# A change to a kernel

A Trainium2 kernel in raw Bass. Each change is traced through the code before it is run; then its result is given, and at the end why.

## The inputs

From the reference program:

~~~python
D_MODEL = 1024
BATCH = 1
SEQ = 2048
DEPTH = 1
DEC_BATCH = 8
DEC_SEQ = 8
PAST_LEN = 4096
PAGE_SIZE = 128
HEAD_DIM = 64
ATTN_WIDTH = D_MODEL // 2
N_HEADS = ATTN_WIDTH // HEAD_DIM
N_KV_HEADS = 2
Q_PER_KV = N_HEADS // N_KV_HEADS
KV_WIDTH = N_KV_HEADS * HEAD_DIM
N_IDX_HEADS = 4
IDX_DIM = 64
TOPK_MAX = 256
Q_BLOCK = 128
ROPE_THETA = 10000.0
SSM_WIDTH = D_MODEL - ATTN_WIDTH
SSM_GROUP = 16
N_SSM_GROUPS = SSM_WIDTH // SSM_GROUP
SSM_STATE = 64
DT_MIN = 1e-3
DT_MAX = 1e-1
D_FF = 4 * D_MODEL
RMS_EPS = 1e-6
NEG = -1e30
OFF_Q = 0
OFF_K = OFF_Q + ATTN_WIDTH
OFF_V = OFF_K + KV_WIDTH
OFF_QI = OFF_V + KV_WIDTH
OFF_KI = OFF_QI + N_IDX_HEADS * IDX_DIM
OFF_WI = OFF_KI + IDX_DIM
OFF_U = OFF_WI + N_IDX_HEADS
IN_WIDTH = OFF_U + SSM_WIDTH
kernel_name = 'hymba_dsa_s5_decoder_step'
~~~

The reference program's inputs, by name, type and shape:

~~~text
x_prompt: float32 [1, 2048, 1024]
x_sample: float32 [8, 8, 1024]
cache_k: float32 [1, 320, 128, 2, 64]
cache_v: float32 [1, 320, 128, 2, 64]
cache_kidx: float32 [1, 320, 128, 64]
state_ssm_re: float32 [1, 8, 32, 64]
state_ssm_im: float32 [1, 8, 32, 64]
page_table: int32 [8, 32]
norm_mix_pre: float32 [1, 1024]
w_in: float32 [1, 1024, 1604]
lambda_re: float32 [1, 32, 64]
lambda_im: float32 [1, 32, 64]
log_dt: float32 [1, 32]
b_re: float32 [1, 32, 64, 16]
b_im: float32 [1, 32, 64, 16]
c_re: float32 [1, 32, 16, 64]
c_im: float32 [1, 32, 16, 64]
d_skip: float32 [1, 512]
w_glu: float32 [1, 512, 512]
b_glu: float32 [1, 512]
w_out: float32 [1, 1024, 1024]
norm_mix_post: float32 [1, 1024]
norm_ffn_pre: float32 [1, 1024]
w_up: float32 [1, 1024, 4096]
w_down: float32 [1, 4096, 1024]
norm_ffn_post: float32 [1, 1024]
~~~

## The kernel

This version passes the check below. Parts that the changes do not touch are left out, as marked.

~~~python
from contextlib import ExitStack
import numpy as np
import concourse.bass as bass
from concourse import mybir
from concourse.alu_op_type import AluOpType as ALU
ACT = mybir.ActivationFunctionType
AX = mybir.AxisListType
F32 = mybir.dt.float32
F32R = mybir.dt.float32r
I32 = mybir.dt.int32
BF16 = mybir.dt.bfloat16
I8 = mybir.dt.int8
P = 128
D = 1024
KD = D // P
SEQ = 2048
NPT = SEQ // P
NT = NPT + 1
NTOK = NT * P
DECB, DECT = 8, 8
NS = DECB * DECT
PAST = 4096
PAGE = 128
NPAGE = PAST // PAGE
# ... lines 25 to 30 left out
G, GC, SS = 32, 16, 64
GP = G // 2
CH = 8
NCH = NTOK // CH
NCP = SEQ // CH
NCU = NCP + DECB
# ... lines 37 to 53 left out
def project_inputs(nc, A, ident, out_ok, stored, par):
    with ExitStack() as ctx:
        sb = lambda n, s, d=F32: ctx.enter_context(nc.sbuf_tensor(n + "_sb1", s, d))
        sem = lambda n: ctx.enter_context(nc.semaphore(n))
        R = {n: sb(n, s) for n, s in (("kiT", [P, NTOK]), ("V", [P, NT, P]), ("wi", [P, NT, NIH]))}
        w_raw = sb("w_raw", [P, 2, IN_W])
        w_hi = sb("w_hi", [P, KD, IN_W], F32R)
        w_lo = sb("w_lo", [P, KD, IN_W], F32R)
        gpre = sb("gpre", [P, KD])
        x_tok = sb("x_tok", [P, 2, D])
        x_sq = sb("x_sq", [P, D])
        xT = sb("xT", [P, 2, KD, P])
        xT_hi = sb("xT_hi", [P, 2, KD, P], F32R)
        xT_lo = sb("xT_lo", [P, 2, KD, P], F32R)
        cs = sb("cs", [P, 2, 2 * HD])
        ssum = sb("ssum", [P, NT])
        rstd = sb("rstd", [P, NT])
        mean_sq = sb("mean_sq", [P, NT])
        rms = sb("rms", [P, NT])
        newton_s = sb("newton_s", [P, 1])
        newton = newton_s[:]
        pr = w_raw
        qh, ql = sb("qh", [P, 2, 4, P], F32R), sb("ql", [P, 2, 4, P], F32R)
        kh, kl = sb("kh", [P, 2, P], F32R), sb("kl", [P, 2, P], F32R)
        q_s, k_s = sb("q_s", [P, 4, P]), sb("k_s", [P, P])
        qiT = sb("qiT", [P, 2, 2, P])
        t1 = sb("t1", [P, 10, HD])
        t2 = sb("t2", [P, 10, HD])
        t3 = sb("t3", [P, 5, HD])
        t4 = sb("t4", [P, 5, HD])
        qk = sb("qk", [P, 2, 10, HD])
        qi = sb("qi", [P, 2, 6, HD])
        pp = [ctx.enter_context(nc.psum_tensor(f"pp{j}", [P, 512], F32)) for j in range(4)]
        pt = [ctx.enter_context(nc.psum_tensor(f"pt{j}", [P, 4, P], F32)) for j in range(2)]
# ... lines 88 to 101 left out
        with nc.Block() as block:
# ... lines 103 to 119 left out
            def store_keys(sp, a, b):
                sp.wait_ge(te_ok, 4 * b)
                sp.wait_ge(copied, b)
                sp.dma_start(A["kiT_d"][:, a * P:b * P], R["kiT"][:, a * P:b * P]).then_inc(stored, 16)
                sp.dma_start(A["V_d"][:, a:b], R["V"][:, a:b]).then_inc(stored, 16)
# ... lines 125 to 130 left out
            def _(sp):
# ... lines 132 to 138 left out
                for t in range(2, NT):
                    sp.wait_ge(xlo_ok, t - 1)
                    sp.wait_ge(sum_ok, t - 1)
                    sp.wait_ge(ropeq, 4 * (t - 1))
                    sp.wait_ge(ropei, 5 * (t - 1))
                    load_tile(sp, t)
                    if t == 2:
# ... lines 146 to 154 stand in the diff
                store_tile(sp, NT - 1)
                store_keys(sp, NT - 3, NT)
                sp.wait_ge(te_ok, 4 * NT + 2)
                sp.dma_start(A["q_s_d"], q_s[:]).then_inc(stored, 16)
                sp.dma_start(A["kT_s_d"], k_s[:, 0:NS]).then_inc(stored, 16)
                sp.dma_start(A["wi_all_d"], R["wi"][:]).then_inc(stored, 16)
                sp.dma_start(A["wi_d"], R["wi"][0:NS, NPT, :]).then_inc(stored, 16)
                for i in range(2):
                    sp.wait_ge(out_ok[i], 144 * ((NT - i + 1) // 2))
                sp.dma_start(A["qi_s_d"], qi[0:NS, (NT - 1) % 2]).then_inc(stored, 16)
                sp.wait_ge(stored, 16 * 9)
            @block.scalar
            def _(act):
# ... lines 168 to 189 left out
                def keep_transposes(t):
# ... lines 191 to 198 left out
                    if t == NT - 1:
# ... lines 200 to 206 left out
                for t in range(NT):
                    if t + 1 < NT:
# ... lines 209 to 212 left out
                    if t == 4:
                        act.wait_ge(par.ld, 16 * len(par.NAMES))
                        act.activation(par.S(DT), par.tile["log_dt"][:], ACT.Exp).then_inc(dt_ok, 1)
                    elif t == 6:
                        act.wait_ge(angles_ok, 1)
                        act.activation(par.S(MAG), par.S(X), ACT.Exp).then_inc(trig_ok, 1)
                        act.activation(par.S(SIN), par.S(RS), ACT.Sin).then_inc(trig_ok, 1)
                        act.activation(par.S(COS), par.S(RC), ACT.Sin).then_inc(trig_ok, 1)
                keep_transposes(NT - 1)
            @block.vector
            def _(dve):
# ... lines 224 to 232 left out
                def turned_low(t):
# ... lines 234 to 236 left out
                    dve.wait_ge(te_ok, 4 * t + 1 if t < NT - 1 else 4 * t + 6)
# ... lines 238 to 241 left out
                S, lamr, lami = par.S, par.tile["lam_re"], par.tile["lam_im"]
                tt = lambda o, a, b, op: c.step(dve.tensor_tensor(o, a, b, op))
                ts = lambda o, a, s1, s2, o1, o2: c.step(dve.tensor_scalar(o, a, s1, s2, o1, o2))
                def angles():
                    dve.wait_ge(dt_ok, 1)
                    dve.wait_ge(par.ld, 16 * len(par.NAMES))
                    c.up(dve.tensor_tensor(S(X), lamr[:], S(DT), ALU.mult))
                    tt(S(TH), lami[:], S(DT), ALU.mult)
# ... lines 250 to 262 left out
                def coefficients():
# ... lines 264 to 267 left out
                    tt(S(Y_), lami[:], lami[:], ALU.mult)
                    c.up(dve.tensor_scalar(S(NAI), S(AI), -1.0, None, ALU.mult))
                    tt(S(X), S(X), S(Y_), ALU.add)
# ... lines 271 to 273 left out
                    tt(S(Y_), S(AI), lami[:], ALU.mult)
                    tt(S(X), S(X), S(Y_), ALU.add)
# ... lines 276 to 290 left out
                for t in range(NT):
                    if t + 1 < NT:
# ... lines 293 to 296 left out
                    cos = cs[:, s, None, 0:HD].to_broadcast([P, 10, HD])
                    sin = cs[:, s, None, HD:2 * HD].to_broadcast([P, 10, HD])
# ... lines 299 to 317 left out
                turned_low(NT - 1)
            @block.gpsimd
            def _(pool):
                for t in range(NT):
                    if t >= 4:
                        par.gather_keys(pool, range(5 * (t - 4), 5 * (t - 3)), par.keys_pool)
# ... lines 324 to 326 left out
                    cos = cs[:, s, None, 0:HD].to_broadcast([P, 5, HD])
                    sin = cs[:, s, None, HD:2 * HD].to_broadcast([P, 5, HD])
# ... lines 329 to 340 left out
            def _(pe):
# ... lines 342 to 363 left out
                def turn(t):
# ... lines 365 to 369 left out
                    for a in range(4):
                        mm = pe.transpose(pt[0][:, a, :], qk[:, s, 2 * a:2 * a + 2, :], ident[:])
                    mm.then_inc(tr_ok, 1)
                    pe.transpose(pt[1][:, 0, :], qk[:, s, 8:10, :], ident[:])
                    pe.wait_ge(ropei, 5 * t + 5)
                    for a in range(3):
                        mm = pe.transpose(pt[1][:, 1 + a, :], qi[:, s, 2 * a:2 * a + 2, :], ident[:])
                    mm.then_inc(tr_ok, 1)
                project_first()
                for t in range(NT):
# ... lines 380 to 383 left out
                turn(NT - 1)
        with nc.Block() as block:
            @block.gpsimd
            def _(pool):
                pool.sem_clear(range(min(s.num for s in spent), max(s.num for s in spent) + 1))
class Count:
    def __init__(self, eng, sem):
        self.eng, self.sem, self.n = eng, sem, 0
# ... lines 392 to 394 left out
    def wait(self):
        self.eng.wait_ge(self.sem, self.n)
# ... lines 397 to 399 left out
def complex_product(eng, c, o_r, o_i, a_r, a_i, b_r, b_i, x):
    c.up(eng.tensor_tensor(x[0], a_r, b_r, ALU.mult))
    c.up(eng.tensor_tensor(x[1], a_i, b_i, ALU.mult))
    c.up(eng.tensor_tensor(x[2], a_r, b_i, ALU.mult))
    c.up(eng.tensor_tensor(x[3], a_i, b_r, ALU.mult))
    c.wait()
    c.up(eng.tensor_tensor(o_r, x[0], x[1], ALU.subtract))
    c.up(eng.tensor_tensor(o_i, x[2], x[3], ALU.add))
# ... lines 408 to 421 stand in the diff
        A = self.A
        for n in numbers:
            if n == numbers[0]:
                eng.wait_ge(self.pages_ld, 16)
            b, p = divmod(n, NPAGE)
            part, q = divmod(p, NPAGE // 2)
            r = eng.value_load(self.pages[0:1, n:n + 1], min_val=0, max_val=A["kidxT_pages"].shape[0] - 1)
            eng.dma_start(A["kidx_d"][q // 4, HD * part:HD * part + HD, b, (q % 4) * PAGE:(q % 4 + 1) * PAGE],
                          A["kidxT_pages"][bass.ds(r, 1)].rearrange("o d t -> (o d) t")).then_inc(got, 16)
def state_space(nc, A, ident, fin_st, par):
    NSC = 2 * DECB
    CT, AT = (P, P, NSC), (0, P, 2 * P)
    NALL = 2 * P + NSC
    HG = GP // 2
    BT_END, W0_END, KT_END, Y = 32, 48, 56, 72
    with ExitStack() as ctx:
        sb = lambda n, s, d=F32: ctx.enter_context(nc.sbuf_tensor(n + "_sb2", s, d))
        sem = lambda n: ctx.enter_context(nc.semaphore(n))
# ... lines 440 to 453 stand in the diff
        Ur = [wf[:, 0:4096], wf[:, 4096:8192], T[:].rearrange("p k g n -> p (k g n)")]
        BA = mix[:, 0:4096]
        BTr, BTi = (mix[:, 4096 + 2048 * k:6144 + 2048 * k].rearrange("p (g n) -> p g n", g=GP) for k in range(2))
        BAr, BAi = (BA[:, 2048 * k:2048 * k + 2048].rearrange("p (g j c) -> p g j c", g=GP, c=GC) for k in range(2))
        tmp = BA.rearrange("p (b g n) -> p b g n", b=4, g=HG)
# ... lines 459 to 465 stand in the diff
        ba_ok, ca_ok, mt_zero, kt_ok, mt_ok = (sem(x) for x in ("ba_ok", "ca_ok", "mt_zero", "kt_ok", "mt_ok"))
        ur_ok, h_ok, y_st, fin_ok = (sem(x) for x in ("ur_ok", "h_ok", "y_st", "fin_ok"))
        dve_own, pool_own = sem("dve_own"), sem("pool_own")
        spent = [*u_ld, h0_ld, bank_full, bank_free, ba_ok, ca_ok, mt_zero, kt_ok, mt_ok, ur_ok, h_ok, y_st, fin_ok,
                 dve_own, pool_own]
# ... lines 471 to 476 stand in the diff
                    sp.dma_start(U[t][0:n], A["u_d"][AT[t] * CH:(AT[t] + n) * CH, :].rearrange("(n j) c -> n j c", j=CH)).then_inc(u_ld[t], 16)
                par.gather_keys(sp, range(par.AT[2], par.AT[3]), par.keys_sp)
                sp.wait_ge(kt_ok, 1)
                sp.wait_ge(mt_zero, 1)
                for j in range(CH):
                    sp.dma_start(MT[j * GC:(j + 1) * GC, :, j * GC:], KT[:, :, 0:(CH - j) * GC]).then_inc(mt_ok, 16)
                sp.wait_ge(mt_ok, 16 * CH)
# ... lines 484 to 502 stand in the diff
                c.up(pool.tensor_copy(CAr[:, :, 0, :], cr[:]))
                c.step(pool.tensor_scalar(CAi[:, :, 0, :], ci[:], -1.0, None, ALU.mult))
                bc = lambda i: sm[:, i, :, None].to_broadcast([P, GP, GC])
                for l in range(1, CH + 1):
                    complex_product(pool, c, CAr[:, :, l, :], CAi[:, :, l, :], CAr[:, :, l - 1, :], CAi[:, :, l - 1, :],
# ... lines 508 to 514 stand in the diff
                def empty(out, fn, func=ACT.Copy, **kw):
                    i = full[0]
                    full[0] += 1
                    act.wait_ge(bank_full, i + 1)
                    act.activation(out, fn(ps[i % 8]), func, **kw).then_inc(bank_free, 1)
                four = lambda n: lambda b: b[:, :].rearrange("p (g m) -> p g m", g=4)[:, :, 0:n]
                for t, n in enumerate(CT):
                    act.wait_ge(u_ld[t], 16)
                    act.activation(Ur[t][0:n].rearrange("p (g j c) -> p j g c", g=G, c=GC), U[t][0:n].rearrange("p j (g c) -> p j g c", c=GC),
                                   ACT.Copy).then_inc(ur_ok, 1)
                for t, n in enumerate(CT):
                    for q in range(8):
                        empty(u8[:, 4 * q:4 * q + 4, AT[t]:AT[t] + n], four(n))
# ... lines 528 to 530 left out
                for v in range(2):
                    for j in range(HG):
                        for k in range(2):
                            empty(w[:, v, k, j, :], lambda b: b[:, 0:NALL])
                    if v == 0:
                        for q in range(8):
                            empty(KT[:, of_bank(q), :], lambda b: b[0:GC, :].rearrange("p (g m) -> p g m", g=4))
                for g in range(G):
                    act.wait_ge(h_ok, g // (2 * HG) + 1)
                    empty(YT[:, g, :], lambda b: b[:, 0:NALL], ACT.Gelu_apprx_tanh)
            @block.vector
            def _(dve):
                c = Count(dve, dve_own)
                tt = lambda o, a, b, op: c.step(dve.tensor_tensor(o, a, b, op))
                ts = lambda o, a, s1, s2, o1, o2: c.step(dve.tensor_scalar(o, a, s1, s2, o1, o2))
                bc = lambda i: sm[:, i, :, None].to_broadcast([P, GP, GC])
                x16 = room(0, 1024, GC)
                complex_product(dve, c, BAr[:, :, CH - 1, :], BAi[:, :, CH - 1, :], br[:], bi[:], bc(CR), bc(CI), x16)
                for j in range(CH - 2, -1, -1):
                    complex_product(dve, c, BAr[:, :, j, :], BAi[:, :, j, :], BAr[:, :, j + 1, :], BAi[:, :, j + 1, :],
# ... lines 551 to 557 stand in the diff
                    c.up(dve.tensor_tensor(S(X), r, r, ALU.mult))
                    tt(S(Y_), i, i, ALU.mult)
                    tt(S(X), S(X), S(Y_), ALU.add)
                    ts(S(X), S(X), -0.5, 1.5, ALU.mult, ALU.add)
                    c.up(dve.tensor_tensor(r, r, S(X), ALU.mult))
                    tt(i, i, S(X), ALU.mult)
                for a, b in ((MAG, R8), (R8, R8), (R8, R8)):
                    tt(S(R8), S(a), S(a), ALU.mult)
# ... lines 566 to 574 left out
                while m < P:
                    if m > 1:
                        unit(Tr[:, :, m - 1], Ti[:, :, m - 1])
                    b_r, b_i = (z[:, :, m - 1:m].to_broadcast([P, GP, m]) for z in (Tr, Ti))
                    complex_product(dve, c, Tr[:, :, m:2 * m], Ti[:, :, m:2 * m], Tr[:, :, 0:m], Ti[:, :, 0:m], b_r, b_i, room(1, 0, m))
                    m *= 2
# ... lines 581 to 587 stand in the diff
                    dve.wait_ge(bank_free, Y if v else W0_END)
                    tr, ti = Tr[:, gs, :], Ti[:, gs, :]
                    c.up(dve.tensor_copy(fin_s[:, :, gs], w[:, v, :, :, 2 * P:2 * P + DECB]))
                    for t in range(2):
                        wr, wi = (w[:, v, k, :, AT[t]:AT[t] + P] for k in range(2))
# ... lines 593 to 601 left out
                        for k, (z, x) in enumerate(((wr, a), (wi, d))):
                            for g in range(HG):
                                first = 0.0 if t == 0 else H[:, k, HG * v + g, P:P + 1]
                                c.up(dve.tensor_tensor_scan(z[:, g, :], sm[:, R8, HG * v + g:HG * v + g + 1].to_broadcast([P, P]), x[:, g, :],
# ... lines 606 to 612 left out
                        if (v, t) == (0, 0):
                            dve.wait_ge(mt_ok, 16 * CH)
# ... lines 615 to 618 left out
                        h_r, h_i = (H[:, k, gs, AT[t] + 1:AT[t] + 1 + m] for k in range(2))
# ... lines 620 to 625 left out
                        c.up(dve.tensor_tensor(fin_p[:, 0, gs], a[:, :, m], b[:, :, m], ALU.subtract))
                        dve.tensor_tensor(fin_p[:, 1, gs], d[:, :, m], e[:, :, m], ALU.add).then_inc(fin_ok, 1)
                        dve.wait_ge(fin_ok, v + 1)
                b8 = lambda i: sm[:, i, :, None].to_broadcast([P, GP, DECB])
                h0r, h0i = (H[:, k, :, 2 * P:2 * P + DECB] for k in range(2))
                x, y = (flat(Ti)[:, GP * DECB * k:GP * DECB * (k + 1)].rearrange("p (g n) -> p g n", g=GP) for k in range(2))
                for k, (p, q, op) in enumerate(((DEN, W_, ALU.subtract), (W_, DEN, ALU.add))):
                    c.up(dve.tensor_tensor(x, h0r, b8(p), ALU.mult))
                    tt(y, h0i, b8(q), ALU.mult)
                    tt(x, x, y, op)
                    tt(fin_s[:, k], fin_s[:, k], x, ALU.add)
                dve.memset(sm[:, Y_, 0:1], 0.0).then_inc(fin_ok, 1)
            @block.tensor
            def _(pe):
                filled = [0]
                def bank():
                    i = filled[0]
                    filled[0] += 1
                    if i >= 8:
                        pe.wait_ge(bank_free, i - 7)
                    return ps[i % 8]
                for t, n in enumerate(CT):
                    pe.wait_ge(ur_ok, t + 1)
                    for q in range(8):
                        b = bank()
                        for g in range(4):
                            z = P * (4 * q + g)
                            mm = pe.transpose(b[:, g * P:g * P + n], Ur[t][0:n, z:z + P], ident[0:n, 0:n])
                        mm.then_inc(bank_full, 1)
                pe.wait_ge(ba_ok, 1)
                for BA in (BAr, BAi):
                    for q in range(4):
                        b = bank()
                        for g in range(4):
                            mm = pe.transpose(b[:, g * P:(g + 1) * P], BA[:, 4 * q + g].rearrange("p j c -> p (j c)"), ident[:])
                        mm.then_inc(bank_full, 1)
                pe.wait_ge(bank_free, BT_END)
                for v in range(2):
                    for j in range(HG * v, HG * v + HG):
                        for BT in (BTr, BTi):
                            b = bank()
                            for g in (2 * j, 2 * j + 1):
                                mm = pe.matmul(b[half(g), 0:NALL], BT[:, j, half(g)], u8[:, g, :], start=True, stop=True)
                            mm.then_inc(bank_full, 1)
                    if v == 0:
                        pe.wait_ge(ca_ok, 1)
                        for q in range(8):
                            b = bank()
                            for i, g in enumerate(range(*of_bank(q).indices(G))):
                                for k, (BA, CA) in enumerate(((BAr, CAr), (BAi, CAi))):
                                    mm = pe.matmul(b[0:GC, i * P:(i + 1) * P], BA[half(g), g // 2, CH - 1, :],
                                                   CA[half(g), g // 2, 0:CH, :], start=k == 0, stop=k == 1)
                            mm.then_inc(bank_full, 1)
                pe.wait_ge(mt_ok, 16 * CH)
                for q in range(G // 4):
                    out = []
                    for g in range(4 * q, 4 * q + 4):
                        out.append(bank()[:, 0:NALL])
                        pe.matmul(out[-1], MT[:, g, :], u8[:, g, :], start=True, stop=False)
                    pe.wait_ge(h_ok, q // 4 + 1)
                    for g in range(4 * q, 4 * q + 4):
                        o = out[g - 4 * q]
                        pe.matmul(o, CAr[half(g), g // 2, 1:CH + 1, :].rearrange("p l c -> p (l c)"), H[half(g), 0, g // 2, :], start=False, stop=False)
                        pe.matmul(o, CAi[half(g), g // 2, 1:CH + 1, :].rearrange("p l c -> p (l c)"), H[half(g), 1, g // 2, :],
                                  start=False, stop=True).then_inc(bank_full, 1)
        with nc.Block() as block:
# ... lines 692 to 698 stand in the diff
    nt = lambda g: 4 + (g == NG - 1)
    BITS, UPPER = 32, 19
    LOWER = BITS - UPPER
    CHOICE = 6
    TICKS = max(UPPER + 1, LOWER + CHOICE)
# ... lines 704 to 726 left out
    KC = 512
    PPC, NC, NK, NPAIR = KC // PAGE, PAST // KC, PAST + DECT, DECB // 2
    CUT = 2064
    def sample_units():
        out = [(("SQ",), 1.0)] + [(("SI", c), 2.0) for c in range(NC + 2)]
        out += [(("SF", n), 3.0) for n in range(BITS + 1)] + [(("SC", n), 3.0) for n in range(CHOICE)]
# ... lines 733 to 736 left out
    BLOCKS = ((0, 64), (64, 64), (128, 64), (192, 64), (256, 2 * DECB))
    N_GATE = 4 * len(BLOCKS)
    SAMPLE = ("SQ", "SI", "SF", "SC", "SS", "SE", "SV", "SO", "GL")
    def feed_units(g):
        T = nt(g)
        out = [(("W", g, 0, i), 5.4) for i in range(T)]
        at = [(2 * i, ("W", g, 1, i), 5.4) for i in range(T)] + [(2 * i + 12, ("N", g, i), 2.0) for i in range(T)]
        at += [(2 * i + 3 + k, ("M", g, i, k), 0.8) for i in range(T) for k in range(9)]
        out += [(u, c) for _, u, c in sorted(at, key=lambda x: (x[0], x[1][0] != "W", x[1][2]))]
# ... lines 746 to 749 left out
        at = [(2 * q, ("D", g, ND - 1, q), 2.7) for q in range(T)]
        at += [(min(2 * i + 3, 2 * T - 1) + k if k < 4 else max(2 * i + 7, 2 * T + i), ("E", g, i, k), 0.8) for i in range(T) for k in range(5)]
        return out + [(u, c) for _, u, c in sorted(at, key=lambda x: (x[0], x[1][0] != "D", x[1][2]))]
    def merge(main, side):
        whole, share = sum(c for _, c in main), sum(c for _, c in side) * 1.04
# ... lines 755 to 762 left out
        return out + [u for u, _ in side[i:]]
    samples, first_side = sample_units(), select_units(0) + attend_units(0)
    plan = [u for u, _ in first_side[:2]] + [("SQ",)] + [u for u, _ in first_side[2:14]]
    for u in merge(first_side[14:], samples[1:]):
        plan += [u] + [("GL", u[1] - 1)] * (u[0] == "SF" and 1 <= u[1] <= N_GATE)
# ... lines 768 to 771 left out
    plan += [u for u, _ in ended + feed_units(NG - 1)] + [("Z",)]
    place = {u: n for n, u in enumerate(plan)}
    for g in range(1, NG):
        assert place["A", g, n_bank(g) + 5] < place["D", g - 1, ND - 2, 0]
# ... lines 776 to 778 left out
    before = {u: None for u in feed}
# ... lines 780 to 782 left out
    for g in range(NG):
# ... lines 784 to 786 left out
        else:
            at = [("D", g - 1, ND - 2, 2), ("D", g - 1, ND - 2, 3), ("D", g - 1, ND - 1, 0), ("D", g - 1, ND - 1, 1)]
            for k in range(8):
                splits_at[at[k // 2]].append(("wo", g, 0, k))
# ... lines 791 to 915 left out
    x2_d = nc.dram_tensor("x2_d", (NT, P, D), F32).ap()
    m_d = nc.dram_tensor("m_d", (NPT, P, SEQ), BF16).ap()
    with ExitStack() as ctx:
        KB = 1024
        SIDE = 44 * KB + 256
        MAIN = 128 * KB
        KS = ctx.enter_context(nc.sbuf_tensor("KS_sb", [P, NKV, SEQ], F32R))
        R = {n: ctx.enter_context(nc.sbuf_tensor(n + "_sb", s, F32)) for n, s in (
            ("kT_s", [P, NS]), ("kiT", [P, NTOK]), ("V", [P, NPT, P]), ("wi", [P, NT, NIH]))}
        base = nc.sbuf_base
        base += -base % 64
        ctx.enter_context(nc.sbuf_tensor("arena", [P, (SIDE + MAIN + 2048 + 64) // 4], F32))
        at = [base]
        def place_at(n, s, d=F32, size=-1):
            t = nc.alloc_sbuf_tensor_at(n + "_b", s, d, offset=at[0])
            n = size if size >= 0 else int(np.prod(s[1:])) * (2 if d == BF16 else 4)
            at[0] += n + -n % 32
            return t
# ... lines 934 to 943 left out
        assert at[0] <= base + MAIN
        ssum, mean, root, rs = (place_at(n, [P, n_stat]) for n in ("ssum", "mean", "root", "rs"))
        newton = place_at("newton", [P, 8])
        side = at[0] + (-at[0] % 64)
        at[0] = side
# ... lines 949 to 955 left out
        end_s = at[0]
        at[0] = side
# ... lines 958 to 967 left out
        end_a = at[0]
        at[0] = side
        XS = [place_at(f"xs_{n}", [P, KD, NS], F32R) for n in ("hi", "lo")]
        HS = place_at("hs", [P, 8, P], F32R)
        FS = place_at("fs", [P, 2, KD, P], F32R)
        hrs = place_at("hrs", [P, 2, NS])
# ... lines 974 to 983 stand in the diff
        zb, sob, wglu = place_at("zb", [P, 2, 4, CH, 64]), place_at("sob", [P, 2, 4, 64, CH]), place_at("wglu", [P, 4, 512])
        gate, bglu = place_at("gate", [P, 2, 512]), place_at("bglu", [P, 4])
        assert at[0] <= base + 56 * KB
        at[0] = after_kv
# ... lines 988 to 994 left out
        qiS = place_at("qiS", [P, DECB, NIH, DECT])
        wcol, sel, wsel = place_at("wcol", [P, 2]), place_at("sel", [P, 2, NS]), place_at("wsel", [P, 2, NS])
        newmask = place_at("newmask", [NS, DECT])
        spt = place_at("spt", [1, DECB * NPAGE], I32)
        q16, qz = place_at("q16", [P, 4, P]), place_at("qz", [P, DECB, NKV, QPK, DECT])
        rep32, rep = place_at("rep32", [NS, DECB, NS]), place_at("rep", [NS, DECB, NS], BF16)
        vn = place_at("vn", [DECT, DECB, P])
        smx, snmx, srsum, srinv = place_at("smx", [P, NC + 2]), place_at("snmx", [P, 1]), place_at("srsum", [P, 1]), place_at("srinv", [P, 1])
        o2, aTs = place_at("o2", [P, 2, HD]), place_at("aTs", [P, 4, P])
        assert at[0] <= base + MAIN, at[0] - base
# ... lines 1005 to 1038 left out
        sem = lambda n: ctx.enter_context(nc.semaphore(n + "_b"))
        pst = lambda n, s: ctx.enter_context(nc.psum_tensor(n, s, F32))
# ... lines 1041 to 1045 left out
        raw_ld, wo_ld = [sem(f"raw_ld{i}_") for i in range(4)], [sem(f"wo_ld{i}_") for i in range(8)]
# ... lines 1047 to 1053 left out
        x2_st, y_st = [sem(f"x2_st{i}_") for i in range(5)], [sem(f"y_st{i}_") for i in range(5)]
        qi_ld, mask_st = [sem("qi_ld0_"), sem("qi_ld1_")], [sem("mask_st0_"), sem("mask_st1_")]
        s_full, s_free, comb_ok, causal_ok, trial_ok, count_ok, mask_ok, own = (
            sem(x) for x in ("s_full", "s_free", "comb_ok", "causal_ok", "trial_ok", "count_ok", "mask_ok", "own"))
        q_ld, m_ld = [sem("q_ld0_"), sem("q_ld1_")], [sem("m_ld0_"), sem("m_ld1_")]
# ... lines 1059 to 1065 stand in the diff
        smask_ok = sem("smask_ok")
        st_full, st_free, sv_ok, so2_ok, aTs_ok, aTs_st = (sem(x) for x in ("st_full", "st_free", "sv_ok", "so2_ok", "aTs_ok", "aTs_st"))
        ki_ld, kv_res = sem("ki_ld"), sem("kv_res")
        z_ld, gl_ld, gl_full, gate_ok, so_ok, so_st = (
            [sem("z_ld0_"), sem("z_ld1_")], *(sem(x) for x in ("gl_ld", "gl_full", "gate_ok", "so_ok")), [sem("so_st0_"), sem("so_st1_")])
        wait = lambda eng, s, v: eng.wait_ge(s, v) if v > 0 else None
        def summed(eng, key):
            if sum_by[key] == "dve":
                eng.wait_ge(free_dve, freed_by[bank_no[key]][1])
            elif key[2] == 0:
                eng.wait_ge(free_act, freed_by[bank_no[key]][1])
            else:
                eng.wait_ge(add_pool, add_no[key])
        def load_index_keys(sp, c):
            sp.dma_start(kic[:, c % 3], A["kidx_d"][c]).then_inc(kic_ld[c % 3], 16)
        def load_pages(eng, i, b):
            r, c = divmod(i, NC)
            for p in range(PPC):
                n = (2 * r + b) * NPAGE + c * PPC + p
                page = eng.value_load(spt[0:1, n:n + 1], min_val=0, max_val=A["kv_pages"].shape[0] - 1)
                eng.dma_start(kv[:, i % SLOTS, b, p], A["kv_pages"][bass.ds(page, 1)].rearrange("o p k c -> (o p) k c")
                              ).then_inc(kv_ld[b][i % SLOTS], 16)
        def sample_loads(eng, b, u):
            if u == ("SI", 3) and b == 0:
                eng.wait_ge(sc_ready, 3)
                load_index_keys(eng, 3)
            elif u == ("SF", 0):
                eng.wait_ge(spt_ld, 16)
                eng.wait_ge(wt_full, NC + 1)
                load_pages(eng, 0, b)
            elif u[0] == "SF" and N_GATE + 2 <= u[1] < N_GATE + 8:
                for i in range(2):
                    eng.wait_ge(so_st[i], 64 * ((len(BLOCKS) + 1 - i) // 2))
                load_pages(eng, u[1] - N_GATE - 1, b)
            elif u[0] == "SC" and u[1] == CHOICE - 1:
                eng.wait_ge(smask_ok, 1)
                for i in (7, 8):
                    load_pages(eng, i, b)
            elif u[0] == "SV":
                r, c = u[1:]
                i = r * NC + c - 3 + SLOTS
                if 0 <= c - 3 < NC and i < NPAIR * NC:
                    eng.wait_ge(sv_ok, (NC + 1) * r + c - 2)
                    load_pages(eng, i, b)
        with nc.Block() as block:
            @block.sync
            def _(sp):
# ... lines 1113 to 1139 left out
                def feed_part(u):
# ... lines 1141 to 1177 left out
                    if kind == "E" and u[3] == 4:
# ... lines 1179 to 1182 left out
                        sp.dma_start(dst, src).then_inc(y_st[i], 16)
# ... lines 1184 to 1227 left out
                def attend_step(s, j):
# ... lines 1229 to 1233 left out
                        if (h, b) == (QPK, 0) and t % 4 < 3:
                            load_query(t + 1, 0)
                        if (h, b) == (0, 0) and t % 4:
                            load_query(t, 1)
                    if tile_at(s, j - 5) is not None:
# ... lines 1239 to 1245 stand in the diff
                sp.dma_start(newmask[:], A["newmask"]).then_inc(ss_ld, 16)
                for b in range(DECB):
# ... lines 1248 to 1254 stand in the diff
                sp.dma_start(rep32[:], A["rep"]).then_inc(ss_ld, 16)
                sp.dma_start(vn[:], A["v_s"].rearrange("(b t) c -> t b c", t=DECT)).then_inc(ss_ld, 16)
                def load_keys():
                    for kv in range(NKV):
                        own_half, other = slice(HD * kv, HD * kv + HD), slice(HD - HD * kv, 2 * HD - HD * kv)
# ... lines 1260 to 1263 left out
                def load_outputs(i):
# ... lines 1265 to 1267 left out
                    for f in range(4):
                        sp.dma_start(zb[:, i % 2, f, :, 0:n], A["z_d"][f, :, :, n0:n0 + n]).then_inc(z_ld[i % 2], 16)
                def store_gated(k):
                    i, f = divmod(k, 4)
                    n0, n = BLOCKS[i]
                    t = -(-n * CH // P)
                    sp.wait_ge(so_ok, k + 1)
                    sp.dma_start(A["so_d"][4 * i:4 * i + t, :, f, :].rearrange("s p q -> p s q"),
                                 sob[:, i % 2, f, 0:n, :].rearrange("p n l -> p (n l)").rearrange("p (s q) -> p s q", q=P)).then_inc(so_st[i % 2], 16)
                for u in plan:
                    if u[0] in SAMPLE:
                        if u == ("SF", N_GATE + 1):
# ... lines 1280 to 1288 stand in the diff
                            load_outputs(0)
                            load_outputs(1)
                        elif u[0] == "GL":
                            if u[1] >= 2:
# ... lines 1293 to 1310 left out
                    elif u[0] == "Z":
                        for i in range(5):
                            sp.wait_ge(y_st[i], 16 * (NG if i < 4 else 1))
# ... lines 1314 to 1316 left out
            def _(pe):
# ... lines 1318 to 1334 left out
                def turn_x(g, i):
                    pe.wait_ge(xn_ok, tile0(g) + i + 1)
                    for b in range(2):
                        x = bank(("N", g, i, b))
                        for a in range(4):
                            mm = pe.transpose(x[:, a * P:(a + 1) * P], acc(i)[:, (4 * b + a) * P:(4 * b + a + 1) * P], ident[:])
# ... lines 1341 to 1397 left out
                def turn_prob(t, h, b):
# ... lines 1399 to 1401 left out
                    for k in range(4 * b, min(4 * b + 4, t + 1)):
                        mm = pe.transpose(x[:, (k - 4 * b) * P:(k - 4 * b + 1) * P], prob[:, n % 2, k * P:(k + 1) * P], ident[:])
# ... lines 1404 to 1428 left out
                def sample_index(c):
                    rows = slice(HD * (c % 2), HD * (c % 2) + HD)
                    if c <= NC:
                        m = KC if c < NC else DECT
                        pe.wait_ge(qiS_ok, 1)
                        if c < NC:
                            pe.wait_ge(kic_ld[(c // 2) % 3], 16 * (c // 6 + 1))
# ... lines 1436 to 1451 left out
                def sample_scores(r, c):
# ... lines 1453 to 1456 left out
                    if c < NC:
                        for b in range(2):
                            pe.wait_ge(kv_ld[b][i % SLOTS], 16 * PPC * (i // SLOTS + 1))
# ... lines 1460 to 1512 left out
                def sample_part(u):
# ... lines 1514 to 1526 left out
                    elif u[0] == "SO" and u[2] == 1:
                        pe.wait_ge(so2_ok, 8 * (u[1] + 1))
                        pe.transpose(ring[0][:, 0:P], o2[:].rearrange("p k d -> p (k d)"), ident[:]).then_inc(st_full, 1)
# ... lines 1530 to 1548 left out
            def _(act):
# ... lines 1550 to 1571 left out
                def behind(u):
# ... lines 1573 to 1575 left out
                    if kind == "W":
                        g, h, i = u[1:]
                        act.wait_ge(ring_full, full_at(u))
                        wait(act, y_st[i], 16 * g if i < 4 else 0)
# ... lines 1580 to 1736 left out
            def _(pool):
# ... lines 1738 to 1795 left out
                def sample_part(u):
                    sample_loads(pool, 1, u)
                    if u[0] == "GL":
# ... lines 1799 to 1803 left out
                        pool.tensor_tensor(sob[:, i % 2, f, 0:n, :].rearrange("p n l -> p l n"), zb[:, i % 2, f, :, 0:n],
                                           gate[:, k % 2, 0:n * CH].rearrange("p (l n) -> p l n", l=CH), ALU.mult).then_inc(so_ok, 1)
                    if u == ("SI", NC):
                        pool.memset(qz[:], 0.0).then_inc(sprep, 1)
                        pool.memset(aTs[:], 0.0).then_inc(sprep, 1)
                        pool.wait_ge(ss_ld, 16 * (5 + DECB))
# ... lines 1810 to 1829 left out
            def _(dve):
# ... lines 1831 to 1978 left out
                def output(t):
# ... lines 1980 to 1984 left out
                    dve.tensor_tensor(o[:, t % 2], po[:], rinv[:, :, None].to_broadcast([P, NH, HD]), ALU.mult).then_inc(o_ok, 1)
# ... lines 1986 to 2056 left out
                def sample_part(u):
                    if u[0] == "SQ":
                        dve.wait_ge(ss_ld, 16 * (5 + DECB))
                        for k in range(2):
                            dve.tensor_scalar(wsel[:, k, :], sel[:, k, :], wcol[:, k:k + 1], None, ALU.mult).then_inc(wsel_ok, 1)
                    elif u[0] == "SI" and 0 <= u[1] - 1 <= NC:
                        w = u[1] - 1
                        m = KC if w < NC else DECT
                        at_ = ((w % 2) * NC // 2 + w // 2) * KC if w < NC else PAST
# ... lines 2066 to 2070 left out
                    elif u[0] == "SF":
# ... lines 2072 to 2074 left out
                    elif u[0] == "SS" and 0 <= u[2] - 1 <= NC:
                        r, k = u[1], u[2] - 1
                        n, m = (NC + 1) * r + k, KC if k < NC else DECT
# ... lines 2078 to 2080 left out
                        dve.tensor_scalar(sprob[:, k * KC:k * KC + m], ring[n % 2][:, 0:m], 1.0, -3e38, ALU.mult, ALU.max,
# ... lines 2082 to 2105 left out
def hybrid_layer(nc, A):
    A = dict(A)
    A["u_d"] = nc.dram_tensor("u_d", (NTOK, G * GC), F32).ap()
    for n in ("qh_d", "ql_d"):
        A[n] = nc.dram_tensor(n, (NT, P, 4, P), F32).ap()
    for n in ("kh_d", "kl_d"):
        A[n] = nc.dram_tensor(n, (P, NTOK), F32).ap()
    A["q_s_d"] = nc.dram_tensor("q_s_d", (P, 4, P), F32).ap()
    A["kT_s_d"] = nc.dram_tensor("kT_s_d", (P, NS), F32).ap()
    qi_d = nc.dram_tensor("qi_d", (NT, P, 2 * P), F32).ap()
    A["wi_d"] = nc.dram_tensor("wi_d", (NS, NIH), F32).ap()
    A["a_d"] = nc.dram_tensor("a_d", (NT, P, 4, P), F32).ap()
    A["so_d"] = nc.dram_tensor("so_d", (NT, P, 4, P), F32).ap()
    A["kidx_d"] = nc.dram_tensor("kidx_d", (PAST // 1024, P, DECB, 512), F32).ap()
    for n, shape in (("kiT", (P, NTOK)), ("V", (P, NT, P)), ("wi_all", (P, NT, NIH))):
        A[n + "_d"] = nc.dram_tensor(n + "_d", shape, F32).ap()
    A["z_d"] = nc.dram_tensor("z_d", (4, P, CH, NCP + 2 * DECB), F32).ap()
    A["qi_s_d"] = nc.dram_tensor("qi_s_d", (NS, NIH + 2, HD), F32).ap()
    with ExitStack() as ctx:
        ident = ctx.enter_context(nc.sbuf_tensor("ident_sb", [P, P], F32))
        ident_ld, stored, fin_st, *out_ok = (ctx.enter_context(nc.semaphore(n)) for n in ("ident_ld", "stored", "fin_st", "out_ok0", "out_ok1"))
        with nc.Block() as block:
            @block.sync
            def _(sp):
                sp.dma_start(ident[:], A["ident"]).then_inc(ident_ld, 16)
                sp.wait_ge(ident_ld, 16)
        with ExitStack() as room:
            par = Parameters(nc, A, ctx, room)
# ... lines 2134 to 2140 stand in the diff
def _layout(a):
    f = np.float32
    by_state = lambda z: z.reshape(GP, 2, SS, *z.shape[2:]).transpose(1, 2, 0, *range(3, z.ndim + 1)).reshape(P, GP, *z.shape[2:])
    x = np.concatenate([a["x_prompt"].reshape(-1, D), a["x_sample"].reshape(-1, D), np.zeros((NTOK - SEQ - NS, D), f)])
    w = a["w_in"][0]
# ... lines 2146 to 2150 left out
    for n, k in (("h0_re", "state_ssm_re"), ("h0_im", "state_ssm_im")):
        h0[n] = np.zeros((P, GP, 16), f)
        h0[n][:, :, :DECB] = by_state(a[k][0].transpose(1, 2, 0))
    sel = np.zeros((4, NIH, DECT, 2, DECB, DECT), f)
    rep = np.zeros((DECB, DECT, DECB, NH, DECT), f)
    for b in range(DECB):
# ... lines 2157 to 2160 left out
    return {
        "ident": np.eye(P, dtype=f), "x_all": x, "xT_all": x.reshape(NT, P, KD, P).transpose(0, 3, 2, 1),
# ... lines 2163 to 2168 left out
        "d_skip": a["d_skip"][0].reshape(G, GC).T, "b_glu": a["b_glu"][0].reshape(4, P).T,
        "w_glu": a["w_glu"][0].reshape(4, P, G * GC).transpose(1, 0, 2), **h0,
# ... lines 2171 to 2174 left out
        "sel": sel.reshape(P, 2, NS), "rep": rep.reshape(NS, DECB, NS), "newmask": np.tile(newmask, (DECB, 1)),
# ... lines 2176 to 2181 left out
def kernel(**inputs):
# ... lines 2183 to 2190 left out
    by_group = lambda z: z.reshape(2, SS, GP, *z.shape[2:]).transpose(2, 0, 1, *range(3, z.ndim + 1)).reshape(G, SS, *z.shape[2:])
    return (r["y_p"].reshape(1, SEQ, D), r["y_s"].reshape(DECB, DECT, D),
            r["k_p"].reshape(1, 1, SEQ, NKV, HD), r["v_p"].reshape(1, 1, SEQ, NKV, HD), r["ki_p"].reshape(1, 1, SEQ, HD),
            by_group(r["hp_re"])[None, None], by_group(r["hp_im"])[None, None],
            r["k_s"].reshape(1, DECB, DECT, NKV, HD), r["v_s"].reshape(1, DECB, DECT, NKV, HD),
            r["ki_s"].reshape(1, DECB, DECT, HD),
            by_group(r["hs_re"]).transpose(2, 0, 1)[None], by_group(r["hs_im"]).transpose(2, 0, 1)[None])
~~~

## The check

Each version is built for the chip and then run in the instruction-level simulator with its race detector on. The run must end, and the outputs must be finite and agree with the reference within bounds. A version can fail by a data race, a semaphore race, a deadlock, NaN or inf, wrong values, a read of memory that it has not written, or a refusal by the build. The simulator fills memory that was never written with NaN and refuses most reads of bytes that still belong to an earlier tile.

## Change 1, to the kernel above

~~~diff
--- before.py
+++ after.py
@@ -146,9 +146,9 @@
                         for name in par.NAMES:
                             sp.dma_start(par.tile[name][:], A[name]).then_inc(par.ld, 16)
                         sp.dma_start(par.pages[:], A["page_table"]).then_inc(par.pages_ld, 16)
+                    if t >= 4:
+                        par.gather_keys(sp, range(par.AT[1] + 4 * (t - 4), par.AT[1] + 4 * (t - 3)), par.keys_sp)
                     store_tile(sp, t - 2)
-                    if t >= 4:
-                        par.gather_keys(sp, range(par.AT[1] + 2 * (t - 4), par.AT[1] + 2 * (t - 3)), par.keys_sp)
                     if t == NT - 2:
                         store_keys(sp, 0, NT - 3)
                 store_tile(sp, NT - 2)
@@ -408,14 +408,15 @@
     c.wait()
 class Parameters:
     NAMES = ("lam_re", "lam_im", "log_dt", "b_re", "b_im", "c_re", "c_im", "d_skip")
-    AT = (0, 5 * (NT - 4), 7 * (NT - 4), 7 * (NT - 4) + 28, 176, DECB * NPAGE)
+    AT = (0, 5 * (NT - 4), 9 * (NT - 4), 9 * (NT - 4) + 28, 186, DECB * NPAGE)
     def __init__(self, nc, A, ctx, room):
         sb = lambda n, s, d=F32: room.enter_context(nc.sbuf_tensor(n + "_par", s, d))
         shapes = ([P, GP],) * 3 + ([P, GP, GC],) * 4 + ([GC, G],)
         self.A, self.tile = A, {n: sb(n, s) for n, s in zip(self.NAMES, shapes)}
         self.sm, self.pages = sb("sm", [P, 21, GP]), sb("pages", [1, DECB * NPAGE], I32)
-        self.ld, self.pages_ld, self.keys_sp, self.keys_pool = (
-            ctx.enter_context(nc.semaphore(n)) for n in ("par_ld", "pages_ld", "keys_sp", "keys_pool"))
+        self.ld, self.pages_ld, self.keys_sp, self.keys_pool, self.z_pool, *self.kic_ld = (
+            ctx.enter_context(nc.semaphore(n)) for n in ("par_ld", "pages_ld", "keys_sp", "keys_pool", "z_pool", "kic_ld0", "kic_ld1", "kic_ld2"))
+        self.kic_at = None
     def S(self, i):
         return self.sm[:, i, :]
     def gather_keys(self, eng, numbers, got):
@@ -440,14 +441,19 @@
         br, bi, cr, ci, dsk = (par.tile[n] for n in ("b_re", "b_im", "c_re", "c_im", "d_skip"))
         T = sb("T", [P, 2, GP, P])
         Tr, Ti = T[:, 0], T[:, 1]
+        CAr = sb("CAr", [P, GP, CH + 1, GC])
+        fin_p, fin_s = sb("fin_p", [P, 2, GP]), sb("fin_s", [P, 2, GP, DECB])
+        eyed = sb("eyed", [GC, G, GC])
+        par.kic_at = nc.sbuf_base + -nc.sbuf_base % 64
+        sb("mix_room", [P, (4 * CH * NALL * 4 + 64) // 4])
+        mix = nc.alloc_sbuf_tensor_at("mix_sb2", [P, 4 * CH * NALL], F32, offset=par.kic_at)
+        kic = nc.alloc_sbuf_tensor_at("kic_sb2", [P, 2, DECB, 512], F32, offset=par.kic_at)
         MT = sb("MT", [P, G, CH * GC])
-        CAr, CAi = sb("CAr", [P, GP, CH + 1, GC]), sb("CAi", [P, GP, CH + 1, GC])
-        mix = sb("mix", [P, 4 * CH * NALL])
+        CAi = sb("CAi", [P, GP, CH + 1, GC])
         u8 = sb("u8", [P, G, NALL])
         w = sb("w", [P, 2, 2, HG, NALL])
         H = sb("H", [P, 2, GP, NALL])
         sm, S = par.sm, par.S
-        fin_p, fin_s = sb("fin_p", [P, 2, GP]), sb("fin_s", [P, 2, GP, DECB])
         flat = lambda z: z.rearrange("p g n -> p (g n)")
         wf = w[:].rearrange("p a b g n -> p (a b g n)")
         U = [z.rearrange("p (j c) -> p j c", j=CH) for z in (flat(MT[:]), flat(H[:, 1])[:, 0:4096], mix[:, 4096:8192])]
@@ -459,7 +465,6 @@
         YT = w[:].rearrange("p a b g n -> p (a b g) n")
         KT = flat(H[:, 0])[0:GC, 0:G * P].rearrange("p (g m) -> p g m", g=G)
         room = lambda k, a, m: [flat(H[:, k])[:, a + GP * m * i:a + GP * m * (i + 1)].rearrange("p (g n) -> p g n", g=GP) for i in range(4)]
-        eyed = mix[0:GC, 8192:8192 + G * GC].rearrange("p (g c) -> p g c", g=G)
         ps = [ctx.enter_context(nc.psum_tensor(f"ps{j}", [P, 512], F32)) for j in range(8)]
         u_ld, h0_ld = [sem("u_ld0"), sem("u_ld1"), sem("u_ld2")], sem("h0_ld")
         bank_full, bank_free = sem("bank_full"), sem("bank_free")
@@ -471,6 +476,10 @@
         half = lambda g: slice((g % 2) * SS, (g % 2) * SS + SS)
         of_bank = lambda q: slice(8 * (q % 4) + q // 4, 8 * (q % 4) + 8, 2)
         with nc.Block() as block:
+            def store_outputs(eng, f, stored):
+                eng.wait_ge(bank_free, Y + 8 * f + 8)
+                for l in range(CH):
+                    eng.dma_start(A["z_d"][f, :, l, :].rearrange("(q c) n -> c q n", c=GC), YT[GC * l:GC * l + GC, 8 * f:8 * f + 8, :]).then_inc(stored, 16)
             @block.sync
             def _(sp):
                 for t, n in enumerate(CT):
@@ -484,19 +493,21 @@
                 for k, name in ((0, "h0_re"), (1, "h0_im")):
                     sp.dma_start(H[:, k, :, 2 * P:NALL], A[name]).then_inc(h0_ld, 16)
                 par.gather_keys(sp, range(par.AT[3], par.AT[4]), par.keys_sp)
-                sp.wait_ge(fin_ok, 2)
-                for f in range(4):
-                    sp.wait_ge(bank_free, Y + 8 * f + 8)
-                    for l in range(CH):
-                        sp.dma_start(A["z_d"][f, :, l, :].rearrange("(q c) n -> c q n", c=GC), YT[GC * l:GC * l + GC, 8 * f:8 * f + 8, :]).then_inc(y_st, 16)
+                for f in range(3):
+                    if f == 2:
+                        sp.wait_ge(fin_ok, 2)
+                        sp.wait_ge(par.keys_sp, 16 * (par.AT[4] - par.AT[1]))
+                        sp.wait_ge(par.keys_pool, 16 * (par.AT[1] + par.AT[5] - par.AT[4]))
+                        for c in range(2):
+                            sp.dma_start(kic[:, c], A["kidx_d"][c]).then_inc(par.kic_ld[c], 16)
+                    store_outputs(sp, f, y_st)
                 sp.wait_ge(fin_ok, 3)
                 for k, name in ((0, "hp_re"), (1, "hp_im")):
                     sp.dma_start(A[name], fin_p[:, k]).then_inc(fin_st, 16)
                 for k, name in ((0, "hs_re"), (1, "hs_im")):
                     sp.dma_start(A[name], fin_s[:, k]).then_inc(fin_st, 16)
                 sp.wait_ge(fin_st, 64)
-                sp.wait_ge(y_st, 16 * 4 * CH)
-                sp.wait_ge(par.keys_sp, 16 * (par.AT[4] - par.AT[1]))
+                sp.wait_ge(y_st, 16 * 3 * CH)
             @block.gpsimd
             def _(pool):
                 c = Count(pool, pool_own)
@@ -508,7 +519,8 @@
                                     bc(AR), bc(NAI), room(0, 0, GC))
                 pool.memset(sm[:, TH, 0:1], 0.0).then_inc(ca_ok, 1)
                 par.gather_keys(pool, range(par.AT[4], par.AT[5]), par.keys_pool)
-                pool.wait_ge(par.keys_pool, 16 * (par.AT[1] + par.AT[5] - par.AT[4]))
+                store_outputs(pool, 3, par.z_pool)
+                pool.wait_ge(par.z_pool, 16 * CH)
             @block.scalar
             def _(act):
                 full = [0]
@@ -551,7 +563,7 @@
                                     bc(AR), bc(AI), x16)
                 dve.memset(sm[:, Y_, 0:1], 0.0).then_inc(ba_ok, 1)
                 dve.wait_ge(ba_ok, 1)
-                tt(eyed, ident[0:GC, None, 0:GC].to_broadcast([GC, G, GC]), dsk[:, :, None].to_broadcast([GC, G, GC]), ALU.mult)
+                tt(eyed[:], ident[0:GC, None, 0:GC].to_broadcast([GC, G, GC]), dsk[:, :, None].to_broadcast([GC, G, GC]), ALU.mult)
                 dve.wait_ge(ur_ok, 1)
                 dve.memset(MT[:], 0.0).then_inc(mt_zero, 1)
                 def unit(r, i):
@@ -581,7 +593,7 @@
                 c.up(dve.tensor_tensor(S(DEN), S(R8), S(PR), ALU.mult))
                 tt(S(W_), S(R8), S(PI_), ALU.mult)
                 dve.wait_ge(bank_free, KT_END)
-                dve.tensor_tensor(KT[:, :, 0:GC], KT[:, :, 0:GC], eyed, ALU.add).then_inc(kt_ok, 1)
+                dve.tensor_tensor(KT[:, :, 0:GC], KT[:, :, 0:GC], eyed[:], ALU.add).then_inc(kt_ok, 1)
                 a, b, d, e = (tmp[:, k] for k in range(4))
                 for v in range(2):
                     gs = slice(HG * v, HG * v + HG)
@@ -692,7 +704,7 @@
             @block.gpsimd
             def _(pool):
                 pool.sem_clear(range(min(s.num for s in spent), max(s.num for s in spent) + 1))
-def blend(nc, A, ident):
+def blend(nc, A, ident, par):
     NG, NU, KQ = 4, DFF // P, 2
     ND = NU // KQ
     RING = 3
@@ -974,10 +986,12 @@
         accs = place_at("accs", [P, D])
         assert max(end_s, end_a, at[0]) <= base + SIDE + MAIN + 2048, (end_s - base, end_a - base, at[0] - base)
         SLOTS = 9
-        at[0] = base
+        assert base <= par.kic_at
+        at[0] = par.kic_at
         kic = place_at("kic", [P, 3, DECB, KC])
         rl = place_at("rl", [P, 4, KC])
         sjunk_a, sjunk = place_at("sjunk_a", [NS, CUT], BF16), place_at("sjunk", [NS, NK], BF16)
+        assert at[0] <= base + 8 * KB * SLOTS
         at[0] = base
         kv = place_at("kv", [P, SLOTS, 2, PPC, 2, P])
         after_kv, at[0] = at[0], base + 8 * KB
@@ -1059,7 +1073,7 @@
         sc_full, sc_free, nmx_ok, prob_ok, tr_full, tr_free, pT_used, o_ok, mz_ok = (
             sem(x) for x in ("sc_full", "sc_free", "nmx_ok", "prob_ok", "tr_full", "tr_free", "pT_used", "o_ok", "mz_ok"))
         aT_st = [sem("aT_st0_"), sem("aT_st1_")]
-        spt_ld, ss_ld, kic_ld, kv_ld = sem("spt_ld"), sem("ss_ld"), [sem(f"kic_ld{i}_") for i in range(3)], [[sem(f"kv_ld{i}_{b}_") for i in range(SLOTS)] for b in range(2)]
+        spt_ld, ss_ld, kic_ld, kv_ld = sem("spt_ld"), sem("ss_ld"), par.kic_ld, [[sem(f"kv_ld{i}_{b}_") for i in range(SLOTS)] for b in range(2)]
         dup_ok, wsel_ok, qiS_ok, sc_ready, rl_ok, wt_full, wt_ok = (sem(x) for x in ("dup_ok", "wsel_ok", "qiS_ok", "sc_ready", "rl_ok", "wt_full", "wt_ok"))
         strial_ok, scount_ok, sprep, ss_full, ss_free, snmx_ok, sprob_ok = (
             sem(x) for x in ("strial_ok", "scount_ok", "sprep", "ss_full", "ss_free", "snmx_ok", "sprob_ok"))
@@ -1239,7 +1253,6 @@
                         store_output(tile_at(s, j - 5))
                 for z in range(2):
                     sp.dma_start(qid[:, :, z, :], A["qi_s_d"][:, 0:NIH, :]).then_inc(dup_ok, 16)
-                load_index_keys(sp, 0)
                 sp.dma_start(R["kiT"][:], A["kiT_d"]).then_inc(ki_ld, 16)
                 sp.dma_start(R["wi"][:], A["wi_all_d"]).then_inc(ki_ld, 16)
                 sp.dma_start(sel[:], A["sel"]).then_inc(ss_ld, 16)
@@ -1248,7 +1261,6 @@
                     sp.dma_start(wcol[32 * (b % 4):32 * (b % 4) + 32, b // 4:b // 4 + 1],
                                  A["wi_d"][b * DECT:(b + 1) * DECT, :].rearrange("t (h o) -> h t o", o=1),
                                  allow_slow_non_contiguous=True).then_inc(ss_ld, 16)
-                load_index_keys(sp, 1)
                 load_index_keys(sp, 2)
                 sp.dma_start(spt[:], A["page_table"]).then_inc(spt_ld, 16)
                 sp.dma_start(q16[:], A["q_s_d"]).then_inc(ss_ld, 16)
@@ -1280,9 +1292,8 @@
                             store_gated(N_GATE - 2)
                             store_gated(N_GATE - 1)
                         sample_loads(sp, 0, u)
-                        if u == ("SI", 3):
+                        if u == ("SF", 0):
                             load_keys()
-                        if u == ("SF", 0):
                             sp.wait_ge(rl_ok, 2 * NC + 2)
                             sp.dma_start(wglu[:], A["w_glu"]).then_inc(gl_ld, 16)
                             sp.dma_start(bglu[:], A["b_glu"]).then_inc(gl_ld, 16)
@@ -2134,7 +2145,7 @@
             project_inputs(nc, {**A, "qi_d": qi_d}, ident, out_ok, stored, par)
             A["qi_d"] = qi_d.rearrange("t p (a q) -> t p a q", a=2)
             state_space(nc, A, ident, fin_st, par)
-        blend(nc, A, ident)
+        blend(nc, A, ident, par)
 _OUTS = {"y_p": (SEQ, D), "y_s": (NS, D), "k_p": (SEQ, NKV * HD), "v_p": (SEQ, NKV * HD), "ki_p": (SEQ, HD),
          "hp_re": (P, GP), "hp_im": (P, GP), "k_s": (NS, NKV * HD), "v_s": (NS, NKV * HD), "ki_s": (NS, HD),
          "hs_re": (P, GP, DECB), "hs_im": (P, GP, DECB)}
~~~

### Trace

1. The hunks, in order.
 - `project_inputs` sp: the gather moves ahead of `store_tile`, with 4 pages a trip instead of 2.
 - `Parameters`: new `AT`, semaphores `z_pool` and `kic_ld[0..2]`, field `kic_at`.
 - `state_space` buffers: reordered; `eyed` gets its own tensor; `mix` and a two-slot `kic` share `kic_at`.
 - sp: stores f=0..2, and loads `kic` 0 and 1 before f=2. Pool: stores f=3 on `z_pool`.
 - DVE: uses `eyed[:]`.
 - `blend`: takes `par`, places `kic` at `par.kic_at`, adds two asserts, uses `par.kic_ld`, drops loads 0 and 1, and moves `load_keys` from ("SI",3) to ("SF",0).

2. Do the page ranges still cover 0..255 once? NT=17, so `AT` = (0, 65, 117, 145, 186, 256). Pool in projection takes 5*(t-4) for t=4..16, giving 0..64. Sp starts 65..68 at t=4, takes 89..92 at t=10 and 113..116 at t=16. State space adds 117..144 and 145..185 on sp, 186..255 on pool. Every page appears once. The `pages_ld` wait tests `n == numbers[0]` on each call, and that load is issued at t=2, before t=4. The moved gather waits for nothing else, so the later `store_tile` cannot be blocked for ever by it.

3. Are the gathered rows complete before `kic` reads `kidx_d`? Sp waits `keys_sp` at 16*(186-65)=1936, and it issued 52+28+41=121 DMAs, which is the full total. It waits `keys_pool` at 16*(65+70)=2160, against 65+70=135 DMAs, again the total. The DMA page of the Trainium skill says only the full count proves landing; these waits are at full counts. Pool dropped its own `keys_pool` wait, but sp has it, and the printed loads of chunks 2 and 3 in `blend` (`load_index_keys(sp, 2)`, and `b == 0` for 3) are on sp too. Ordered.

4. Does `kic` in `state_space` overwrite live `mix` bytes? NALL=272, so `mix` is 4*8*272*4=34816 bytes; the room is 34880, which absorbs up to 63 bytes of alignment. `kic` needs 2*8*512*4=32768 bytes. Users of `mix`: `U[2]`, BA, BT and `tmp`. The last printed `tmp` reads are the two ops for `fin_p`, the second incrementing `fin_ok`. Sp waits `fin_ok` 2, the v=1 value. DVE waits `bank_free` Y=72 before v=1; banks run 24+8+16+8+16=72, so every PE read of BT and BA has ended. The later DVE part uses `flat(Ti)`, `H`, `fin_s` and `sm`. None is in `mix`. The first `fin_p` op is ahead of the incrementing one on a strict FIFO engine and also raises `dve_own`. Lines 593 to 625 are partly left out, but nothing printed touches `mix` later. The overlap is closed by `fin_ok`.

5. `eyed`: `tt(eyed[:], ...)` writes all of [16,32,16] before the `kt_ok` addition reads it; `c.step` with `Count` covers it as before. The operands are SBUF on VectorE, legal.

6. Output stores. Stores f=0 and f=1 no longer wait for `fin_ok` 2. They read `YT` groups 0..15 after `bank_free` 80 and 88, counts raised by the ACT ops that wrote those groups. Nothing overwrites `YT` later in this block. f=2 waits 96, and f=3 waits 104 on pool; 72+32=104 is reached. `y_st` is 16*24, matching 3*8 DMAs; `z_pool` is 128, matching 8. Pool sources are SBUF, no PSUM and no cast, so an ordinary software-generated copy. Both waits are in the block before the memory is given up.

7. Space in `state_space`, in bytes: ident 512, parameters 192+4096+128+1344+1024=6784, T 16384, CAr 9216, fin 1152, eyed 2048, room 34880, MT 16384, CAi 9216, u8, w and H 3*34816=104448. The sum is 201024, under about 212992.

8. Does `assert base <= par.kic_at` hold? From the end of ident, `blend` takes KS 16384, kT_s 256, kiT 8704, V 8192 and wi 272, in all 34808-1000: summed exactly, 16384+256=16640, +8704=25344, +8192=33536, +272=33808. `state_space` takes 6784+16384+9216+1152+2048=35584. So `kic_at` is about base+1776. Then kic 49152, rl 8192, sjunk_a 4128 and sjunk 8208 total 69680; the end is about base+71456, under 73728. Both asserts hold.

9. Do the shifted buffers meet new neighbours? `zb` through `bglu` end by base+56 KiB=57344. `sjunk_a` now begins near 1776+57344=59120, further away. `rl` ends there and overlaps kv slot 7, but slots 7 and 8 load after `smask_ok`. Slots 1 to 6 end at 56 KiB, below sjunk. Slot 0 waits `wt_full` NC+1, and the gating loads come after that on sp plus `rl_ok`. Index-key reads and rl reads precede. Closed.

10. Are `kic` slots 0 and 1 still intact when `blend` reads them? They span about base+1776..34544. The resident tensors lie below base. The removed first load had no printed wait, so this area was already free at block start. Sets in the side region lie above MAIN. The bytes are written under `kic_sb2` and read under the `blend` name; both are fixed-address raw tensors with the same [slot, b, 512] layout. Whether an allocation marks bytes as unwritten is not shown; the kernel already overlays addresses freely through `place_at`.

11. Semaphores. `kic_ld` and `z_pool` come from the outer `ctx`, before the `spent` groups, so they should lie outside the cleared number ranges. Slot 0 counts 16 from state space then 32 from chunk 3; PE waits `16 * (c // 6 + 1)`: c=0 gives 16, c=6 gives 32. Chunk 3 is issued after `sc_ready` 3. Slot 1 gets 16, slot 2 gets 16 in `blend`. Consistent, and PE waits before reading even if a DMA crosses the block end.

12. Can moving `load_keys` deadlock? At ("SF",0) sp first waits `wt_full` 9, which needs PE through the SI units. If an attention unit needing `KS` came earlier in `plan`, PE would stop. The first side list is `select_units(0) + attend_units(0)`, and `merge` spreads samples in proportion. SI costs 2.0*10=20, against SF 99, SC 18 and the attention samples, so SF 0 falls in a small early fraction, while selection for two tiles precedes attention. The unit costs of selection and attention, in 704 to 726, are left out; the printed share favours SF 0 first.

13. Forecast: no certain fault appears. The riskiest new access is the early `kic` load over `mix`, closed by `sp.wait_ge(fin_ok, 2)` with full `keys_sp` and `keys_pool` waits. Residual risk lies in the carry-over between blocks and the unseen plan order. A pass is expected.

Verdict before the run: it passes the check (chance of passing: 82 in 100).

### Result

The version read memory that it had not written, or went out of bounds.

~~~text
RuntimeError: Attempt to read data for sbuf tensor kic_b_8642 (id: 110) accessed memory that's potentially conflicting with
  - kic_sb2_5348 (line 450, 
~~~

## Trying a fix

Step 10 treated the write through `kic_sb2` and the read through the `blend` name as harmless because both tensors have fixed addresses; the message refuses exactly this read of `kic_b` over `kic_sb2`, and is cut after `line 450,`. The repair must carry one tensor object across both functions.

~~~diff
--- before.py
+++ after.py
@@ -448,5 +448,4 @@
         sb("mix_room", [P, (4 * CH * NALL * 4 + 64) // 4])
         mix = nc.alloc_sbuf_tensor_at("mix_sb2", [P, 4 * CH * NALL], F32, offset=par.kic_at)
-        kic = nc.alloc_sbuf_tensor_at("kic_sb2", [P, 2, DECB, 512], F32, offset=par.kic_at)
         MT = sb("MT", [P, G, CH * GC])
         CAi = sb("CAi", [P, GP, CH + 1, GC])
@@ -454,4 +453,5 @@
         w = sb("w", [P, 2, 2, HG, NALL])
         H = sb("H", [P, 2, GP, NALL])
+        kic = par.kic = nc.alloc_sbuf_tensor_at("kic_sb2", [P, 3, DECB, 512], F32, offset=par.kic_at)
         sm, S = par.sm, par.S
         flat = lambda z: z.rearrange("p g n -> p (g n)")
@@ -988,6 +988,6 @@
         SLOTS = 9
         assert base <= par.kic_at
-        at[0] = par.kic_at
-        kic = place_at("kic", [P, 3, DECB, KC])
+        kic = par.kic
+        at[0] = par.kic_at + 3 * DECB * KC * 4
         rl = place_at("rl", [P, 4, KC])
         sjunk_a, sjunk = place_at("sjunk_a", [NS, CUT], BF16), place_at("sjunk", [NS, NK], BF16)
~~~

All loads and reads of the index keys now name `kic_sb2`, so the bytes of slots 0 and 1 keep their owner. The tensor has three slots, 49152 bytes; its third overlaps `MT` in address but is written only in `blend`. Allocating it after `H` leaves the other `state_space` addresses alone, and `rl` still starts at `par.kic_at` plus 49152. The remaining risk is a race or plan-order fault that the refused read hid. Chance of passing: 79 in 100.

The patched version passed the check.

The run confirms that one tensor object shared by both functions satisfies the check; the patched version was not run on a chip. The patch quiets the check by meeting its ownership rule: the program moves the same bytes to the same addresses in the same order. It gives up neither the early loads nor any overlap. The fix text says that the repair must carry one tensor object; that is needed only to keep the early loads, since the kernel before the change passed with all three slots loaded under the name in `blend`. Allocating `kic` after `H` was not tested alone, so the run does not show that this placement is needed. The forecast's "All loads and reads" rests on left-out PE lines for the reads.

## Why change 1 failed

The rule that decides the case is the check's stated refusal of bytes that still belong to an earlier tile: the tensor that wrote them owns them, whatever address another tensor is given. Before the change `blend` loaded all three slots through its own `kic`, so its reads had an owner. The first refused read is likely PE's in `sample_index(0)`, whose operand line is not printed.

Only the checker objects. Both names give the same bytes the same layout (KC is 512), and PE waits on `kic_ld` at 16, the full increment, which the Trainium skill's DMA page says means that all data has landed. The failing version was not run on a chip.

The trace in hindsight. Step 10 went wrong. It saw that the bytes are "written under `kic_sb2` and read under the `blend` name", then closed the matter because "the kernel already overlays addresses freely through `place_at`". It assumed without checking that those overlays carry data from one name to another. The printed overlay of `kic` and `kv` from `base` in the kernel before the change reuses space: each name gets its own loads before its reads. The removed loads of slots 0 and 1, set beside the stated check, showed a first read with no write under that name.

Step 13 then named the `mix` overlap as the riskiest access, though `sp.wait_ge(fin_ok, 2)` closes it. It left the carry-over between blocks as a residual risk, and its forecast of a pass was wrong. The byte results of step 8 stand on a recount. The page counts of steps 2 and 3 also recount correctly. The patched version kept those counts and addresses and passed.

To carry over. When a change moves a load into an earlier stage and the later stage reads the bytes through its own fixed-address tensor, check that writer and reader use the same tensor handle. Equal address, equal layout and a correct semaphore wait do not satisfy this simulator's ownership check.
